# A change to a kernel

A Trainium2 kernel in raw Bass for eight cores. Each change is traced through the code before it is run; then its result is given, and at the end why.

## The inputs

From the reference program:

~~~python
D_MODEL = 1024
BATCH = 8
SEQ = 2048
DEPTH = 1
N_MEM = 256
CONV_DIM = 512
CONV_WIDTH = 31
N_HEADS = 8
N_KV_HEADS = 2
HEAD_DIM = 64
WINDOW = 128
BLOCK = 128
N_MEM_HEADS = 4
MEM_HEAD_DIM = 128
N_BUCKETS = 32
MAX_DISTANCE = 128
N_BRANCHES = 3
D_FF = int(math.ceil(8 * D_MODEL / 3 / 256)) * 256
DEEPNORM_ALPHA = (2 * DEPTH) ** 0.25
DEEPNORM_BETA = (8 * DEPTH) ** -0.25
LN_EPS = 1e-5
NEG_INF = -1e30
ATTN_Q_DIM = N_HEADS * HEAD_DIM
KV_DIM = N_KV_HEADS * HEAD_DIM
MEM_DIM = N_MEM_HEADS * MEM_HEAD_DIM
IN_WIDTHS = (2 * CONV_DIM, ATTN_Q_DIM, KV_DIM, KV_DIM, MEM_DIM, N_BRANCHES * D_MODEL)
IN_DIM = sum(IN_WIDTHS)
kernel_name = "hybrid_conv_window_gqa_memory_encoder"
def setup_inputs(seed: int = 0) -> dict:
    key = jax.random.key(seed)
    ks = jax.random.split(key, 24)
    f32 = jnp.float32
    L = DEPTH
    def nrm(k, shape, scale):
        return jax.random.normal(k, shape, f32) * scale
    beta = DEEPNORM_BETA
    return {
        "x": nrm(ks[0], (BATCH, SEQ, D_MODEL), 1.0),
        "mem": nrm(ks[1], (BATCH, N_MEM, D_MODEL), 1.0),
        "rel_bias": nrm(ks[2], (N_BUCKETS, N_HEADS), 0.5),
        "w_in": nrm(ks[3], (L, D_MODEL, IN_DIM), D_MODEL ** -0.5),
        "b_gate": nrm(ks[4], (L, N_BRANCHES * D_MODEL), 0.1),
        "conv_dw_w": nrm(ks[5], (L, CONV_WIDTH, CONV_DIM), CONV_WIDTH ** -0.5),
        "conv_dw_b": nrm(ks[6], (L, CONV_DIM), 0.02),
        "conv_ln_g": 1.0 + nrm(ks[7], (L, CONV_DIM), 0.02),
        "conv_ln_b": nrm(ks[8], (L, CONV_DIM), 0.02),
        "w_conv_out": nrm(ks[9], (L, CONV_DIM, D_MODEL), beta * CONV_DIM ** -0.5),
        "attn_sink": nrm(ks[10], (L, N_HEADS), 0.5),
        "w_attn_out": nrm(ks[11], (L, ATTN_Q_DIM, D_MODEL), beta * ATTN_Q_DIM ** -0.5),
        "w_mem_kv": nrm(ks[12], (L, D_MODEL, 2 * MEM_DIM), D_MODEL ** -0.5),
        "w_mem_out": nrm(ks[13], (L, MEM_DIM, D_MODEL), beta * MEM_DIM ** -0.5),
        "w_o": nrm(ks[14], (L, D_MODEL, D_MODEL), beta * D_MODEL ** -0.5),
        "ln1_g": 1.0 + nrm(ks[15], (L, D_MODEL), 0.02),
        "ln1_b": nrm(ks[16], (L, D_MODEL), 0.02),
        "w_ffn_in": nrm(ks[17], (L, D_MODEL, 2 * D_FF), D_MODEL ** -0.5),
        "w_ffn_out": nrm(ks[18], (L, D_FF, D_MODEL), beta * D_FF ** -0.5),
        "ln2_g": 1.0 + nrm(ks[19], (L, D_MODEL), 0.02),
        "ln2_b": nrm(ks[20], (L, D_MODEL), 0.02),
    }
~~~

## The kernel

This version passes the check below. Parts that the changes do not touch are left out, as marked.

~~~python
import math
import numpy as np
import concourse.bass as bass
import concourse.mybir as mybir
from concourse.bass_utils import run_bass_kernel_spmd
F32 = mybir.dt.float32
BF16 = mybir.dt.bfloat16
I32 = mybir.dt.int32
ALU = mybir.AluOpType
AF = mybir.ActivationFunctionType
D = 1024
T = 2048
NMEM = 256
IN_DIM = 5376
DFF = 2816
ALPHA = 2.0 ** 0.25
LN_EPS = 1e-5
KB = 1024
UW = T + 48
ORDER = (
    "wawawaawwawaaaawaawawwtamwawamtwwcmwaawuamcwtwcwawcmawcmmamcwawawcautwccamcuaacutwtwawmacmamwuwac"
    "cwcacwamccawwatwctwwacaagwaucwwacccaogmaggggcmoagacawgmccamtamgagcwoumcucwwcatwumcgacaawgcwmcaucc"
# ... lines 23 to 25 left out
class Signal(dict):
    def __init__(self, nc, name, by=1):
        super().__init__()
        self.sem, self.n, self.by = nc.alloc_semaphore(name), 0, by
    def count(self, step):
        self.n += self.by
        self[step] = (self.sem, self.n)
        return self[step]
class Queue:
    def __init__(self, eng):
        self.eng, self.reached = eng, {}
    def wait_ge(self, sem, value):
        if self.reached.get(id(sem), 0) < value:
            self.reached[id(sem)] = value
            self.eng.wait_ge(sem, value)
class Plan:
    def __init__(self, nc):
        self.steps = []
        self.full_n, self.drained_n, self.last = [0] * 8, [0] * 8, [None] * 8
        self.full_sem = [nc.alloc_semaphore(f"full_{b}") for b in range(8)]
        self.drained_sem = [nc.alloc_semaphore(f"drained_{b}") for b in range(8)]
        self.bank, self.room, self.full, self.drained, self.behind = {}, {}, {}, {}, {}
        self.split, self.next = True, 0
        self.pairs, self.singles = [0, 2], [4, 5, 6, 7]
        self.held = [False] * 8
        self.tail = None
    def add(self, *step):
        self.steps.append(step)
        self.behind[step] = self.tail
        return step
    def take(self, n):
        if self.split:
            ring = self.pairs if n == 2 else self.singles
            b = ring.pop(0)
            ring.append(b)
        else:
            self.next = (self.next + (n == 2 and self.next % 2)) % 8
            b, self.next = self.next, (self.next + n) % 8
        for i in range(n):
            assert not self.held[b + i]
            self.held[b + i] = True
        return b
    def fill(self, step, n=1, onto=None):
        b = self.take(n) if onto is None else onto
        self.bank[step] = b
        self.room[step] = [self.last[b + i] for i in range(n) if self.last[b + i]]
        self.full_n[b] += 1
        self.tail = self.full[step] = (self.full_sem[b], self.full_n[b])
        return b
    def drain(self, step, b, n=1, free=True):
        self.drained_n[b] += 1
        self.drained[step] = (self.drained_sem[b], self.drained_n[b])
        for i in range(n):
            self.last[b + i] = self.drained[step]
            self.held[b + i] = not free
    def use(self, *step, n=1):
        self.add(*step)
        self.drain(step, self.fill(step, n), n)
        return step
def make_plan(nc):
    p = Plan(nc)
    sig = {}
    def signal(name, by=1):
        sig[name] = Signal(nc, name, by)
        return sig[name]
# ... lines 91 to 104 left out
    def evac(*step):
        s = p.use(*step)
        ring["evac"] += 1
        place[s] = "ACT" if ring["evac"] % 3 else "DVE"
    def th_take(s):
        r = ring["th"] % 3
        ring["th"] += 1
        place[s], freed[s] = r, th_end[r]
        return r
    have_u, taps_due = set(), []
    def taps_pump():
        while taps_due:
            k, c = divmod(taps_due[0], 4)
            if (min(k + 1, 3), c) not in have_u:
                return
            p.add("TAPS", taps_due.pop(0))
    def taps(i):
        if i < 16:
            taps_due.append(i)
            taps_pump()
    cached = [0]
    def cache(n):
        at, cached[0] = cached[0], min(22, cached[0] + n)
        p.add("CACHE", at, cached[0])
    due = []
    def glu_gate(k, c):
        th_take(p.use("GLUG", k, c))
    def glu_a(k, c):
        s = p.use("GLUA", k, c)
        place[s] = place["GLUG", k, c]
        th_end[place[s]] = p.drained[s]
        have_u.add((k, c))
        taps_pump()
    def conv_c(k, c):
        s = p.use("CONV", k, c)
        conv.count(s)
        taps(4 * k + c + 3)
        due.append(("CONVB", k, c))
    def conv_split(k):
        split.count(p.add("SPLIT", k))
    def conv_row(k):
        p.use("ROW", k)
    def conv_bcast(k):
        p.use("BCAST", k, n=2)
    def conv_fin(k, c):
        z1.count(p.add("NORM", k, c))
        due.append(("TANH", k, c))
# ... lines 152 to 168 left out
    def scores(n, kb):
        if not (0 <= n + kb - 1 < 16 and n < 16):
            return
        s = p.use("SCORE", n, kb, n=2)
        r = ring["prob"] % 6
        ring["prob"] += 1
        place[s] = place["PMUL", n, kb] = r
        freed[s] = prob_end.get(r)
        due.append(("PMUL", n, kb))
    prob_end = {}
    def values(n):
        s = p.use("VALUE", n, n=2)
        for kb in range(3):
            if ("SCORE", n, kb) in place:
                prob_end[place["SCORE", n, kb]] = p.full[s]
    def gate0(tt, j, b):
        s = p.use("GATE", tt, j, b)
        r = ring["gb"] % 5
        ring["gb"] += 1
        place[s], freed[s] = r, gb_end[r]
    gb_end = [None] * 5
    def out0(tt, j, b):
        s = p.use("OUT", tt, j, b)
        r = place[s] = place["GATE", tt, j, b]
        if b:
            gsum.count(s)
            gb_end[r] = gsum[s]
            if b == 2:
                gb_end[place["GATE", tt, j, 0]] = gsum[s]
    def xsum_step(Q, i):
        xsum.count(p.add("XSUM", Q, i))
    def wsum_step(dp, b, behind=None):
        s = p.add("WSUM", dp, b)
        wsum.count(s)
        p.behind[s] = behind or p.behind[s]
    def straight(items):
        for f in items:
            f()
            tick()
    def glu(k, cs=range(4)):
        return [f for c in cs for f in (lambda c=c: glu_gate(k, c), lambda c=c: glu_a(k, c))]
    def qs(k):
        return [lambda h=h: evac("Q", k, h) for h in range(4)]
    def kv(k):
        return [lambda: evac("K", k), lambda: evac("V", k)]
    def qms(k):
        return [lambda h=h: evac("QM", k, h) for h in range(4)]
    def gates0(tt):
        return [f for j in range(2) for b in range(3)
                for f in (lambda j=j, b=b: gate0(tt, j, b), lambda j=j, b=b: out0(tt, j, b))]
# ... lines 219 to 232 left out
    def then(f, g):
        return lambda: (f(), g())
    for at, g in ((-12, lambda: xsum_step(0, 0)), (-9, lambda: xsum_step(0, 1)), (-6, lambda: wsum_step(1, 0)),
                  (-3, lambda: xsum_step(0, 2))):
        mains[at] = then(mains[at], g)
    def attention(n):
        v = [lambda: values(n - 1)] if n else []
        if n == 16:
            return v
        s = [lambda kb=kb: scores(n, kb) for kb in range(3)]
        return [s[0], s[1], v[0], s[2]] if n else [s[1], s[2]]
    def memory(u):
        return ([lambda: p.use("MSCORE", u, n=2)] if u < 16 else []) + ([lambda: p.use("MVALUE", u - 1, n=2)] if u else [])
    def conv_list(k):
        return ([lambda c=c: conv_c(k, c) for c in range(4)] +
                [lambda: p.use("STATS", k), lambda: conv_split(k), lambda: conv_row(k), lambda: conv_bcast(k),
                 lambda: p.add("CENTER", k, 0), lambda: p.add("CENTER", k, 2)] +
                [lambda c=c: conv_fin(k, c) for c in range(4)])
# ... lines 251 to 277 left out
    def tile_for(s):
        *at, end = tiles.pop(0)
        place[s], freed[s] = tuple(at), end
# ... lines 281 to 312 left out
        def branch(name):
            p.fill(p.add(name, u))
# ... lines 315 to 367 left out
        at = p.tail
        unit(3, 0, b, [lambda: wsum_step(3, b + 1, at)] if b < 2 else [])
    p.add("LOADWO")
    for tb in range(2):
        p.add("X", tb)
    w1sum = signal("ffn_weight_sums")
    st = signal("row_squares")
    mean = signal("row_means")
    var = signal("row_variance_terms")
    rs = signal("row_rstd")
# ... lines 378 to 384 left out
    def load_w1(u):
        if u < 44 and u not in w1_seen:
            w1_seen.add(u)
            s = p.add("W1", u)
            freed[s] = w1_end.get(u % 4)
    folded = set()
    def fold_w1(u):
        if u < 44 and u not in folded:
            folded.add(u)
            w1sum.count(p.add("W1SUM", u))
# ... lines 395 to 403 left out
    for tb in range(3, 16):
# ... lines 405 to 409 left out
    def rows_small(tb):
        s = p.add("LNS", tb)
        mean.count(s)
        var.count(s)
        rs.count(s)
    stores = []
    def store_rows():
        while stores:
            p.add("XST", stores.pop(0))
    def center(tb):
        p.add("LNC", tb)
    def scale(tb):
        ln1.count(p.add("LNR", tb))
        stores.append(tb)
    def lines(t, lo, hi):
        if lo <= t - 3 < hi:
            x1b.count(p.add("LNB", t - 3))
        if lo <= t - 4 < hi:
            p.fill(p.add("XT", t - 4))
        if lo <= t < hi:
            st.count(p.add("LNQ", t))
            rows_small(t)
        if lo <= t - 4 < hi:
            s = p.add("XTE", t - 4)
            p.drain(s, p.bank["XT", t - 4])
    def rows(t, lo, hi):
        if lo <= t - 2 < hi:
            scale(t - 2)
        if lo <= t - 1 < hi:
            center(t - 1)
    def chain(t, lo, hi):
        store_rows()
        lines(t, lo, hi)
        rows(t, lo, hi)
    def token_sums(P):
        for i in range(4):
            fsum.count(p.add("FSUM", P, i))
# ... lines 447 to 514 left out
    for tb in range(16):
# ... lines 516 to 544 left out
    def f2_part(tb, n):
        i = got.get(tb, 0)
        got[tb] = min(44, i + n)
        s = p.add("F2", tb, i, got[tb])
        if i == 0:
            p.fill(s, 2)
            p.bank["F2", tb] = p.bank[s]
            p.room["F2", tb] = p.room[s]
            p.full["F2", tb] = p.full[s]
        p.tail = p.full["F2", tb]
    def drain_f1(u, tb):
        f1(None, u, lambda: f2_part(tb, 5))
    ln2r = signal("ln2_rows")
    form = signal("w2_sums")
    asum = signal("ffn_activation_sums")
    vr2 = signal("ln2_variance")
    part2 = signal("ln2_scaled")
    cent = signal("ln2_centered")
    def load_hb(tb):
        p.add("HB", tb)
    def small(tb):
        vr2.count(p.add("L2S", tb))
        rs.count(("L2S", tb))
    def center2(tb):
        cent.count(p.add("L2C", tb))
    def scale2(tb):
        ln2r.count(p.add("L2R", tb))
        p.add("OST", tb)
        if tb < 7:
            load_hb(tb + 3)
    def f2_block(tb, hooks={}):
        cuts = sorted((44 - at, f) for at, f in hooks.items())
        for at, f in cuts:
            f2_part(tb, at - got.get(tb, 0))
            f()
        f2_part(tb, 44)
        s = p.add("L2H", tb)
        p.drain(s, p.bank["F2", tb], 2)
        st.count(p.add("L2Q", tb))
        if tb == 9:
            return [lambda: small(tb), lambda: center2(tb), lambda: scale2(tb)]
        small(tb)
        if tb == 7:
            return lambda: (center2(tb), scale2(tb))
        center2(tb)
        scale2(tb)
    def w2_sum(name, lo, hi):
        form.count(p.add(name, lo, hi))
# ... lines 593 to 599 left out
    for tb in range(3):
        load_hb(tb)
    for tb in range(8):
        rows7 = f2_block(tb, {24: lambda: f1(22, None, part="head"), 8: lambda: f1(22, None, part="second")} if tb == 7 else {})
        if tb in (1, 2):
# ... lines 605 to 615 left out
    for tb in range(11, 16):
        load_hb(tb)
    w2_sum("T1", 7, 11)
    w2_sum("T2", 0, 6)
    w2_sum("T2", 6, 11)
    def act_sum(tb, i):
        asum.count(p.add("ASUM", tb, i))
    def act_sums(tb):
        return [lambda i=i: act_sum(tb, i) for i in range(6)]
    for f in act_sums(10):
        f()
    f2_block(8)
    w2_sum("T4", 0, 6)
    todo = f2_block(9) + [lambda: w2_sum("T4", 6, 11)]
    def stats2(tb):
        vr2.count(p.add("PS", tb))
        rs.count(("PS", tb))
    def square(tb, h):
        st.count(p.add("PQ", tb, h))
    def pair_row(tb, i, parts):
        ln2r.count(p.add("PR", tb, i, parts))
        p.add("OSTP", tb, i, parts)
    def pair_rows(tb, parts=1):
        return ([lambda i=i: cent.count(p.add("PC", tb, i, parts)) for i in range(parts)] +
                [lambda i=i: pair_row(tb, i, parts) for i in range(parts)])
    def f2_pair(tb, todo, counts):
        last = tb == 14
        a, b = tb, tb + 1
        def filler(i):
            for _ in range(counts[i]):
                if todo:
                    todo.pop(0)()
        def product(name, bank=None, keep=False, read=True):
            s = p.add(name, tb)
            bk = p.fill(s, onto=bank)
            if read:
                p.drain(s, bk, free=not keep)
            return bk
        def p2():
            product("B2")
            square(a, 0)
        def p5():
            return product("B5", keep=True)
        def p3():
            product("B3", z)
            square(a, 1)
        def p7():
            product("B7", x, keep=True)
            square(b, 1)
# ... lines 665 to 674 left out
            z = p5()
        filler(3)
        if not last:
            p7()
            filler(4)
            p3()
            filler(5)
            stats2(a)
            product("B4", x)
        else:
            p3()
            filler(4)
            stats2(a)
            cent.count(p.add("PC", a, 0, 1))
            p7()
            s = p.add("B8", tb)
            p.drain(s, x)
            part2.count(p.add("PA", a))
            ln2r.count(("PA", a))
            p.add("OSTP", a, 0, 1)
            product("B4")
        square(b, 0)
        while todo:
            todo.pop(0)()
        stats2(b)
        ends["pair", tb] = p.tail
    counts = (1, 1, 2, 1, 2, 2)
    for tb in (10, 12):
        f2_pair(tb, todo + act_sums(tb + 2), counts)
        todo = pair_rows(tb) + pair_rows(tb + 1)
    f2_pair(14, todo, counts)
    for f in pair_rows(15, 2):
        f()
    return p, sig, place, freed, ends
def build_nc():
    nc = bass.Bass("TRN2", target_bir_lowering=False)
    def din(name, shape):
        return nc.dram_tensor(name, list(shape), F32, kind="ExternalInput").ap()
# ... lines 713 to 734 left out
    out_d = nc.dram_tensor("out", [T, D], F32, kind="ExternalOutput").ap()
    gexp_d = nc.dram_tensor("gexp_scratch", [8, 512], BF16, kind="Internal")
    u_d = nc.dram_tensor("u_scratch", [128, 4, T + 48], BF16, kind="Internal")
    w1b_d = nc.dram_tensor("w1_bf16_cache", [22, 128, 4, 4, 128], BF16, kind="Internal").ap()
    y_d = nc.dram_tensor("y_scratch", [T, D], F32, kind="Internal").ap()
    ARENA = nc.alloc_sbuf_tensor("arena", [128, int(203.75 * KB) // 2], BF16)
# ... lines 741 to 754 left out
    ident_bf = nc.alloc_sbuf_tensor("ident_bf", [128, 128], BF16)
    ident_f = nc.alloc_sbuf_tensor("ident_f", [128, 128], F32)
    ones_bf = nc.alloc_sbuf_tensor("ones_bf", [128, 128], BF16)
    bgate = nc.alloc_sbuf_tensor("bgate_sb", [128, 24], F32)
    dwsc = nc.alloc_sbuf_tensor("dwsc_sb", [128, 128], F32)
    ident4 = nc.alloc_sbuf_tensor("ident4", [128, 32], F32)
    cvec = nc.alloc_sbuf_tensor("cvec_sb", [128, 12], F32)
    esink8 = nc.alloc_sbuf_tensor("esink8", [128, 8], F32)
    rb33 = nc.alloc_sbuf_tensor("rb33", [32, 8], F32)
    stt = nc.alloc_sbuf_tensor("stt", [128, 4, 4], F32)
    mvt = nc.alloc_sbuf_tensor("mvt", [128, 4, 4], F32)
    hsum = nc.alloc_sbuf_tensor("hsum", [128, 2, 16], F32)
    eps_t = nc.alloc_sbuf_tensor("eps_t", [128, 3], F32)
    rs16 = nc.alloc_sbuf_tensor("rs16", [128, 32], F32)
    dnt = nc.alloc_sbuf_tensor("dnt", [128, 2, 8], F32)
    rdt = nc.alloc_sbuf_tensor("rdt", [128, 2, 8], F32)
    mdn = nc.alloc_sbuf_tensor("mdn", [128, 2, 4], F32)
    cst_s = nc.alloc_sbuf_tensor("cst_s", [128, 4, 8], F32)
    sp3 = nc.alloc_sbuf_tensor("sp3", [128, 4, 6], BF16)
    row6 = nc.alloc_sbuf_tensor("row6", [6, 512], BF16)
    msk = nc.alloc_sbuf_tensor("msk", [6, 2, 128], BF16)
    ps = nc.alloc_psum_tensor("ps", [128, 8, 512], F32)
    psb = ps[:].bitcast(BF16)
    PSTEP = ps[:].ap[0][0]
    def bank2(b):
        return ps[:, b:b + 2, :].rearrange("p a b -> p (a b)")
# ... lines 781 to 817 left out
    WSLOT = ((0, 1), (3, 2))
    xh = xT.rearrange("p (q i) k t -> p q i k t", q=2)
    SG = [V(140.5, [128, 3, 4, 512]), V(156.5, [128, 3, 4, 512])]
    WS = {(dp, b): V(o, [128, 3, 4, 128]) for dp, at in ((1, (152.5, 172.5, 193.75)), (2, (152.5, 172.5, 193.75)), (3, (48, 172.5, 51)))
# ... lines 822 to 824 left out
    ln2t = [ln1t[:, i, :] for i in range(2)]
    X1 = [V(o, [128, D], F32) for o in (8, 12, 156.5, 160.5)] + [V(68 + 4 * i, [128, D], F32) for i in range(12)]
    HB = [V((112, 58, 62)[tb % 3], [128, D], F32) for tb in range(11)] + [V(o, [128, D], F32) for o in (16, 20, 24, 28, 48.5)]
# ... lines 828 to 833 left out
    SP = [V(32 + 8.25 * i, [128, 3, 11, 128]) for i in range(2)]
    J0, J1 = V(116.5, [128, 20, 1024]), V(54, [128, 2, 1024])
    SA = V(156.5, [128, 3, 4, 512])
# ... lines 837 to 840 left out
    TU = [V(168.5 + 2 * i, [128, 512], F32) for i in range(3)]
    TG = [V(174.5 + 2 * i, [128, 512], F32) for i in range(6)]
    junk = V(201.75, [128, D])
    def tile(at):
        return (wide if at[0] == "V" else gb)[at[1]]
    def halves(P, A):
        return [A[:, P, i, 4 * j:4 * j + 4, :] for i in range(2) for j in range(2)]
    def unit_parts(u):
        n = u % 22 // 2 % 2
        return TU if u % 2 else [TG[n], TG[2 + n], TG[4], TG[5]]
    def x1_halves(u):
        return halves(u // 22, x1T)
    def hb_home(tb):
        return tb % 3 if tb < 11 else tb - 8
    def pair_cols(tb):
        c0 = (tb % 8) * 128
        return slice(c0, c0 + 128), slice(c0 + 128, c0 + 256)
    L, H = slice(0, 512), slice(512, 1024)
    def w2_blocks(lo, hi):
        return [W2[:, 11 * k + lo:11 * k + hi, 512 * n:512 * n + 512] for k in range(2) for n in range(2)]
    p, sig, place, freed, ends = make_plan(nc)
    full, drained, room, bank, behind = p.full, p.drained, p.room, p.bank, p.behind
    landed = {}
    def lands(sem, *keys, n=1):
        for key in keys:
            landed_n[id(sem)] = landed_n.get(id(sem), 0) + 16 * n
            landed[key] = (sem, landed_n[id(sem)])
    landed_n = {}
    bias_in, small_in = nc.alloc_semaphore("bias_in"), nc.alloc_semaphore("small_in")
    lands(bias_in, "bias", n=2)
    lands(small_in, "small", n=5)
    block_in = [nc.alloc_semaphore(f"block_in{i}") for i in range(16)]
    row_in = [nc.alloc_semaphore(f"row_in{i}") for i in range(16)]
# ... lines 874 to 878 left out
    for name in ("wq", "wkv", "wqm", "memt", "wmk0", "wmk1", "bias_out", "bias_rev", "wo", "ln1t0", "ln1t1", "ln2t0", "ln2t1"):
        lands(nc.alloc_semaphore(name + "_in"), name)
    taps_in = [nc.alloc_semaphore(f"taps_in{i}") for i in range(3)]
    for i in range(16):
        lands(taps_in[i % 3], ("taps", i), n=4)
    wg_in = [[nc.alloc_semaphore(f"wg_in{r}{b}") for b in range(3)] for r in range(2)]
    wout_in = [nc.alloc_semaphore(f"wout_in{r}") for r in range(2)]
# ... lines 886 to 889 left out
    cache_in = nc.alloc_semaphore("w1_cached")
    lands(cache_in, "w1_cached", n=sum(s[0] == "CACHE" for s in p.steps))
    w1_in = [nc.alloc_semaphore(f"w1_in{i}") for i in range(4)]
    for u in range(44):
        lands(w1_in[u % 4], ("w1", u))
    w2_in = [nc.alloc_semaphore(f"w2_in{i}") for i in range(11)]
    for i in range(11):
        lands(w2_in[i], ("w2", i), n=2)
    hb_in = [nc.alloc_semaphore(f"hb_in{i}") for i in range(8)]
    out_in = [nc.alloc_semaphore(f"out_in{i}") for i in range(3)]
# ... lines 900 to 912 left out
    dve_step = nc.alloc_semaphore("dve_step")
    act_step = nc.alloc_semaphore("act_step")
    pool_step = nc.alloc_semaphore("pool_step")
    def tensor_program():
        pe = Queue(nc.tensor)
        def mm(out, w, rhs, start, stop, onto=False):
            return nc.tensor.matmul(out, w, rhs, start=start, stop=stop, skip_group_check=onto)
        def wait_room(s):
            for sem, n in room[s]:
                pe.wait_ge(sem, n)
        def project(s, k, w):
            wait_room(s)
            for kc in range(8):
                if kc % 4 == 0:
                    pe.wait_ge(*landed["xt", k, kc // 4])
                ins = mm(ps[:, bank[s], :], w(kc), xT[:, k, kc, :], kc == 0, kc == 7)
            ins.then_inc(full[s][0], 1)
        def product(s, w, rhs, n, first, dst=None):
            dst = ps[:, bank[s], :] if dst is None else dst
            for j in range(n):
                ins = mm(dst, w(j), rhs(j), first and j == 0, j == n - 1, not first)
            ins.then_inc(full[s][0], 1)
        def transposes(s, src, n):
            for i in range(n):
                ins = nc.tensor.transpose(psb[:, bank[s], i * 128:(i + 1) * 128], src(i), ident_bf[:])
            ins.then_inc(full[s][0], 1)
        def branch_ready(tt, b):
            if b == 0:
                pe.wait_ge(*max(sig["conv_swish"]["SWISH", tt, c] for c in range(4)))
            elif b == 1:
                for n in range(4 * tt, 4 * tt + 4):
                    pe.wait_ge(*drained["OT", n])
            else:
                for u in range(4 * tt, 4 * tt + 4):
                    pe.wait_ge(*drained["MT", u])
            return (U0, qT, qmT)[b]
        for s in p.steps:
# ... lines 950 to 1157 left out
            elif kind in ("A1", "A2", "A3", "A4", "A5", "A6", "A7"):
                u = at[0]
                P, W = u // 22, w1s[u % 4]
# ... lines 1161 to 1202 left out
            elif kind[0] == "B" and kind[1] in "1234567":
                tb = at[0]
                a, c = pair_cols(tb)
                S = SP[tb // 2 % 2]
# ... lines 1207 to 1232 left out
    def acts_ready(q, P, j, half):
        up = 22 * P + j // 2 * 2 + 1
        done = sig["ffn_activations"]
        if j % 2 == 0:
            q.wait_ge(*(drained["A4", up] if half else done["A2", up]))
        else:
            q.wait_ge(*(done[("A3", up), 22] if half else done["A3", up]))
    def scalar_program():
        act = Queue(nc.scalar)
        steps_n = [0]
        def step(ins):
            steps_n[0] += 1
            ins.then_inc(act_step, 1)
            return act_step, steps_n[0]
        def evacuate(s, dst, src):
            if place[s] == "ACT":
                act.wait_ge(*full[s])
                nc.scalar.copy(dst, src).then_inc(drained[s][0], 1)
        def free(s):
            if freed[s] == "wide":
                act.wait_ge(*ends["wide"])
                act.wait_ge(*max(sig["conv_swish"]["SWISH", 3, c] for c in range(4)))
            elif freed[s]:
                act.wait_ge(*freed[s])
# ... lines 1257 to 1260 left out
        for s in p.steps:
            kind, *at = s
            if kind == "GLUG":
                act.wait_ge(*full[s])
                free(s)
                nc.scalar.activation(th2[place[s]], ps[:, bank[s], :], AF.Tanh, scale=0.5).then_inc(drained[s][0], 1)
            elif kind == "BIAS":
                act.wait_ge(*full[s])
# ... lines 1269 to 1287 left out
            elif kind == "SCORE":
# ... lines 1289 to 1292 left out
                flat = PTw[place[s]].rearrange("p a b -> p (a b)")
                nc.scalar.activation(flat, bank2(bank[s]), AF.Exp, scale=0.125).then_inc(drained[s][0], 1)
            elif kind == "MSCORE":
                u = at[0]
# ... lines 1297 to 1299 left out
                nc.scalar.activation(PTm[u % 2].rearrange("p a b -> p (a b)"), bank2(bank[s]), AF.Exp,
                                     scale=scale_m).then_inc(drained[s][0], 1)
            elif kind == "CONV":
                k, c = at
                act.wait_ge(*full[s])
                act.wait_ge(*full["MV", 1])
                if k:
                    act.wait_ge(*sig["conv_swish"]["SWISH", k - 1, c])
                nc.scalar.activation(cvs[c], ps[:, bank[s], :], AF.Identity, bias=cvec[:, c:c + 1]).then_inc(sig["conv_copied"].sem, 1)
                if k:
                    act.wait_ge(*full["STATS", k - 1])
# ... lines 1311 to 1317 left out
            elif kind == "TANH":
# ... lines 1319 to 1322 left out
                nc.scalar.activation(th2[place[s]], cvs[c], AF.Tanh, bias=cvec[:, 8 + c:9 + c],
                                     scale=cvec[:, 4 + c:5 + c]).then_inc(sig["conv_tanh"].sem, 1)
                act.wait_ge(*sig["conv_tanh"][s])
                nc.scalar.activation(cvs[c], cvs[c], AF.Identity, bias=cvec[:, 8 + c:9 + c],
                                     scale=cvec[:, 4 + c:5 + c]).then_inc(sig["conv_affine"].sem, 1)
            elif kind == "GATE":
                tt, j, b = at
# ... lines 1330 to 1332 left out
                nc.scalar.activation(gb[place[s]], ps[:, bank[s], :], AF.Tanh, bias=bgate[:, b * 8 + j:b * 8 + j + 1],
                                     scale=0.5).then_inc(drained[s][0], 1)
            elif kind in ("P1", "P6", "P7"):
                act.wait_ge(*full[s])
                free(s)
                nc.scalar.copy(tile(place[s]), ps[:, bank[s], :]).then_inc(drained[s][0], 1)
            elif kind in ("TH11", "TH22", "TH12"):
# ... lines 1340 to 1342 left out
                act.wait_ge(*drained[{"TH11": "P2", "TH22": "C22", "TH12": "P3"}[kind], u])
                nc.scalar.activation(buf, buf, AF.Tanh, bias=bgate[:, dc:dc + 1], scale=0.5).then_inc(sig["gate_tanh"].sem, 1)
            elif kind == "P4":
                dp, Q, b = at[0]
# ... lines 1347 to 1349 left out
                nc.scalar.activation(tile(place[s]), ps[:, bank[s], :], AF.Tanh, bias=bgate[:, dc:dc + 1],
                                     scale=0.5).then_inc(drained[s][0], 1)
            elif kind == "SILUT":
                act.wait_ge(*ends["gates"])
                act.wait_ge(*consts["eps"])
                nc.scalar.activation(dnt[:, 0, 0:1], eps_t[:, 0:1], AF.Silu)
            elif kind == "LNQ":
# ... lines 1357 to 1360 left out
                if tb:
                    act.wait_ge(*sig["row_squares"]["LNQ", tb - 1])
                nc.scalar.activation(junk, X1[tb], AF.Square, accum_out=stt[:, tb % 4, 1:2]).then_inc(sig["row_squares"].sem, 1)
            elif kind == "LNS":
                tb = at[0]
                mv, sm = mvt[:, tb % 4, :], hsum[:, 0, tb:tb + 1]
                nc.scalar.activation(mv[:, 0:1], sm, AF.Identity, scale=1.0 / D).then_inc(sig["row_means"].sem, 1)
                nc.scalar.activation(mv[:, 1:2], sm, AF.Square, scale=1.0 / D)
                act.wait_ge(*sig["row_squares"]["LNQ", tb])
                nc.scalar.activation(mv[:, 3:4], stt[:, tb % 4, 1:2], AF.Identity, bias=eps_t[:, 1:2],
                                     scale=1.0 / D).then_inc(sig["row_variance_terms"].sem, 1)
            elif kind == "LNB":
                tb = at[0]
# ... lines 1374 to 1405 left out
            elif kind == "A4" and at[0] % 2 == 0:
                T_ = unit_parts(at[0])
# ... lines 1408 to 1413 left out
            elif kind == "L2Q":
                tb = at[0]
                act.wait_ge(*drained["L2H", tb])
                nc.scalar.activation(junk, HB[tb], AF.Square, accum_out=stt[:, tb % 4, 1:2]).then_inc(sig["row_squares"].sem, 1)
            elif kind == "PQ":
                tb, h = at
                c = H if h else L
                act.wait_ge(*drained[square_after(tb, h)])
                if junk_last:
                    act.wait_ge(*junk_last)
                nc.scalar.activation(junk[:, c], HB[tb][:, c], AF.Square,
                                     accum_out=stt[:, tb % 4, 1 + h:2 + h]).then_inc(sig["row_squares"].sem, 1)
                junk_last = sig["row_squares"][s]
            elif kind == "PA":
                tb = at[0]
                act.wait_ge(*sig["ln2_centered"]["PC", tb, 0, 1])
                act.wait_ge(*sig["row_rstd"]["PS", tb])
                nc.scalar.activation(HB[tb], HB[tb], AF.Identity, scale=rs16[:, 16 + tb:17 + tb]).then_inc(sig["ln2_scaled"].sem, 1)
    def square_after(tb, h):
        if tb % 2 == 0:
            return ("B3" if h else "B2", tb)
        return ("B7" if h else "B4", tb - 1)
    def vector_program():
        dve = Queue(nc.vector)
        steps_n = [0]
        def step(ins):
            steps_n[0] += 1
            ins.then_inc(dve_step, 1)
            return dve_step, steps_n[0]
        def tt(out, a, b, op):
            return nc.vector.tensor_tensor(out=out, in0=a, in1=b, op=op)
        def stt_(out, a, scalar, b, op0, op1, total=None):
            return nc.vector.scalar_tensor_tensor(out=out, in0=a, scalar=scalar, in1=b, op0=op0, op1=op1, accum_out=total)
        def ts(out, a, s1, s2, op0, op1=None):
            if op1 is None:
                return nc.vector.tensor_scalar(out=out, in0=a, scalar1=s1, scalar2=s2, op0=op0)
            return nc.vector.tensor_scalar(out=out, in0=a, scalar1=s1, scalar2=s2, op0=op0, op1=op1)
        def evacuate(s, dst, src):
            if place[s] == "DVE":
                dve.wait_ge(*full[s])
                nc.vector.tensor_copy(dst, src).then_inc(drained[s][0], 1)
        def fold(raw, sums, last):
            B, S = (a.rearrange("p s k c -> p s (k c)") for a in (raw, sums))
            t = step(tt(S[:, 0:2, :], B[:, 1:3, :], B[:, 0:2, :], ALU.subtract))
            dve.wait_ge(*t)
            t = step(tt(S[:, 2, :], B[:, 2, :], S[:, 0, :], ALU.subtract))
            dve.wait_ge(*t)
            tt(B[:, 1, :], B[:, 3, :], S[:, 2, :], ALU.subtract).then_inc(last, 1)
        def token_sum(A, S, i, last):
            A11, A12, A21, A22 = A
            out, a, b = ((S[:, 0], A21, A22), (S[:, 1], S[:, 0], A11), (A21, A11, A21), (S[:, 2], A12, S[:, 1]))[i]
            f = "p k t -> p (k t)"
            tt(out.rearrange(f), a.rearrange(f), b.rearrange(f), ALU.subtract if i else ALU.add).then_inc(last, 1)
        def add_bank(buf, s):
            tt(buf, buf, ps[:, bank_of(s), :], ALU.add).then_inc(drained[s][0], 1)
        def bank_of(s):
            return bank[("P5", s[1]) if s[0] == "C22" else s]
# ... lines 1471 to 1475 left out
        dve.wait_ge(*landed["small"])
        ts(bgate[:], bgate[:], 0.5, None, ALU.mult).then_inc(tables.sem, 1)
        ts(cvec[:, 4:12], cvec[:, 4:12], 0.5, None, ALU.mult).then_inc(tables.sem, 1)
        var_t, split_t = {}, None
        for s in p.steps:
# ... lines 1481 to 1570 left out
            elif kind == "STATS":
# ... lines 1572 to 1576 left out
                t1 = step(ts(mv[:, 0:4], ps[:, b, 0:4], 1.0 / 512, None, ALU.mult))
                ts(ex, ps[:, b, 4:8], 1.0 / 512, LN_EPS, ALU.mult, ALU.add).then_inc(drained[s][0], 1)
                dve.wait_ge(*t1)
                t3 = step(tt(tmp, mv[:, 0:4], mv[:, 0:4], ALU.mult))
# ... lines 1581 to 1583 left out
            elif kind == "SPLIT":
                k = at[0]
                v, y, tmp = cst_s[:, 1, 0:4], cst_s[:, 0, 4:8], cst_s[:, 2, 0:4]
                dve.wait_ge(*var_t[k])
                t = step(ts(y.bitcast(I32), v.bitcast(I32), -0.5, 1597463007.0, ALU.mult, ALU.add))
                for _ in range(3):
# ... lines 1590 to 1620 left out
            elif kind == "NORM":
                k, c = at
                dve.wait_ge(*var_t[k, c])
                tt(cvs[c], cvs[c], rstdb, ALU.mult).then_inc(sig["conv_scaled"].sem, 1)
            elif kind == "SWISH":
# ... lines 1626 to 1700 left out
            elif kind == "LNR":
                tb = at[0]
                dve.wait_ge(*sig["row_rstd"]["LNS", tb])
                dve.wait_ge(*var_t["c", tb])
                dve.wait_ge(*landed["ln1t1"])
                stt_(X1[tb], X1[tb], rs16[:, tb:tb + 1], ln1t[:, 1, :], ALU.mult, ALU.add).then_inc(sig["ln1_rows"].sem, 1)
            elif kind == "A2":
                u = at[0]
# ... lines 1709 to 1727 left out
            elif kind == "T1":
# ... lines 1729 to 1731 left out
                if lo == 7:
                    pass2_done(dve)
                tt(T1[lo], B12, B11, ALU.subtract).then_inc(sig["w2_sums"].sem, 1)
            elif kind == "T3":
                lo, hi = at
                B11, B12, B21, B22 = w2_blocks(lo, hi)
                w2_ready(dve)
                dve.wait_ge(*ends["pass1"])
                tt(T3[:, lo:hi, :], B22, B12, ALU.subtract).then_inc(sig["w2_sums"].sem, 1)
            elif kind == "T2":
                lo, hi = at
# ... lines 1743 to 1745 left out
            elif kind == "T4":
                lo, hi = at
                B11, B12, B21, B22 = w2_blocks(lo, hi)
                dve.wait_ge(*sig["w2_sums"]["T2", 6, 11])
                tt(T4[:, lo:hi, :], B21, T2[:, lo:hi, :], ALU.subtract).then_inc(sig["w2_sums"].sem, 1)
            elif kind == "ASUM":
                tb, i = at
                a, b = pair_cols(tb)
                S = SP[tb // 2 % 2]
# ... lines 1755 to 1762 left out
                out, x, y = ((S[:, 0, 0:9], J0[:, 0:9, b], J0[:, 11:20, b]), (S[:, 0, 9:11], J0[:, 9:11, b], J1[:, :, b]),
                             (S[:, 1], S[:, 0], J0[:, 0:11, a]), (J0[:, 0:11, b], J0[:, 0:11, a], J0[:, 0:11, b]),
                             (S[:, 2, 0:9], J0[:, 11:20, a], S[:, 1, 0:9]), (S[:, 2, 9:11], J1[:, :, a], S[:, 1, 9:11]))[i]
                tt(out, x, y, ALU.add if i < 2 else ALU.subtract).then_inc(done.sem, 1)
            elif kind == "L2H":
                tb = at[0]
                dve.wait_ge(*full["F2", tb])
                dve.wait_ge(*landed["hb", tb])
                stt_(HB[tb], HB[tb], ALPHA, bank2(bank["F2", tb]), ALU.mult, ALU.add, hsum[:, 1, tb:tb + 1]).then_inc(drained[s][0], 1)
            elif kind == "L2S":
                tb = at[0]
# ... lines 1774 to 1778 left out
                dve.wait_ge(*t)
                stt_(mv[:, 1:2], st[:, 1:2], 1.0 / D, mv[:, 1:2], ALU.mult, ALU.subtract).then_inc(sig["ln2_variance"].sem, 1)
            elif kind == "L2C":
                tb = at[0]
                dve.wait_ge(*sig["ln2_variance"]["L2S", tb])
                for i in range(2):
                    dve.wait_ge(*landed[f"ln2t{i}"])
                stt_(HB[tb], HB[tb], mvt[:, tb % 4, 0:1], ln2t[0], ALU.subtract, ALU.mult).then_inc(sig["ln2_centered"].sem, 1)
            elif kind == "L2R":
                tb = at[0]
                dve.wait_ge(*sig["row_rstd"]["L2S", tb])
                dve.wait_ge(*sig["ln2_centered"]["L2C", tb])
                stt_(HB[tb], HB[tb], rs16[:, 16 + tb:17 + tb], ln2t[1], ALU.mult, ALU.add).then_inc(sig["ln2_rows"].sem, 1)
            elif kind in ("B1", "B2", "B3", "B4", "B5", "B6", "B7", "B8"):
                tb = at[0]
                a, b = tb, tb + 1
                X, c = HB[a if kind in ("B1", "B2", "B6", "B3") else b], L if kind in ("B1", "B2", "B4", "B8") else H
                first = kind in ("B1", "B5", "B6", "B8") or (kind == "B4" and tb < 14)
                sums = {"B2": hsum[:, 1, a:a + 1], "B3": mvt[:, a % 4, 3:4], "B7": mvt[:, b % 4, 3:4], "B4": hsum[:, 1, b:b + 1]}
                of = ("B7", tb) if kind == "B8" else s
                dve.wait_ge(*full[of])
                if first:
                    dve.wait_ge(*landed["hb", b if kind in ("B5", "B4", "B8") else a])
                else:
                    dve.wait_ge(*drained[{"B2": "B1", "B3": "B6", "B7": "B5", "B4": "B8"}[kind], tb])
                stt_(X[:, c], X[:, c], ALPHA if first else 1.0, ps[:, bank[of], :], ALU.mult, ALU.add,
                     sums.get(kind)).then_inc(drained[s][0], 1)
            elif kind == "PS":
                tb = at[0]
                st, mv = stt[:, tb % 4, :], mvt[:, tb % 4, :]
                dve.wait_ge(*drained[square_after(tb, 0)])
                dve.wait_ge(*drained[square_after(tb, 1)])
                t = step(ts(mv[:, 0:1], hsum[:, 1, tb:tb + 1], mv[:, 3:4], 1.0 / D, ALU.add, ALU.mult))
                var_t["m", tb] = t
                dve.wait_ge(*t)
                t4 = step(stt_(mv[:, 1:2], mv[:, 0:1], mv[:, 0:1], eps_t[:, 0:1], ALU.mult, ALU.subtract))
                for h in range(2):
                    dve.wait_ge(*sig["row_squares"]["PQ", tb, h])
                t5 = step(ts(st[:, 3:4], st[:, 1:2], st[:, 2:3], 1.0 / D, ALU.add, ALU.mult))
                dve.wait_ge(*t4)
                dve.wait_ge(*t5)
                tt(mv[:, 1:2], st[:, 3:4], mv[:, 1:2], ALU.subtract).then_inc(sig["ln2_variance"].sem, 1)
            elif kind == "PC":
                tb, i, parts = at
                n = D // parts
                c = slice(i * n, i * n + n)
                dve.wait_ge(*var_t["m", tb])
                stt_(HB[tb][:, c], HB[tb][:, c], mvt[:, tb % 4, 0:1], ln2t[0][:, c], ALU.subtract, ALU.mult).then_inc(
                    sig["ln2_centered"].sem, 1)
            elif kind == "PR":
                tb, i, parts = at
                n = D // parts
                c = slice(i * n, i * n + n)
                dve.wait_ge(*sig["row_rstd"]["PS", tb])
                dve.wait_ge(*sig["ln2_centered"]["PC", tb, i, parts])
                stt_(HB[tb][:, c], HB[tb][:, c], rs16[:, 16 + tb:17 + tb], ln2t[1][:, c], ALU.mult, ALU.add).then_inc(
                    sig["ln2_rows"].sem, 1)
    def w2_ready(q):
        for i in range(11):
            q.wait_ge(*landed["w2", i])
    def pass2_done(q):
        q.wait_ge(*ends["pass2"])
        q.wait_ge(*sig["ffn_activations"]["A3", 43])
        q.wait_ge(*drained["A4", 43])
    def gpsimd_program():
        pool = Queue(nc.gpsimd)
        steps_n = [0]
        def step(ins):
            steps_n[0] += 1
            ins.then_inc(pool_step, 1)
            return pool_step, steps_n[0]
        def load(key, dst, src):
            nc.gpsimd.dma_start(out=dst, in_=src).then_inc(landed[key][0], 16)
        def load_glu(c, i):
            load(("glu", c, i), wglu[:, c, i], w_glu_d[:, c, i])
        def load_xt(k):
            for h in range(2):
                load(("xt", k, h), xT[:, k, 4 * h:4 * h + 4, :], xt_d[:, k, 4 * h:4 * h + 4, :])
        def power(out, v):
            return nc.gpsimd.tensor_tensor(out=out, in0=v, in1=eps_t[:, 2:3], op=ALU.pow)
# ... lines 1859 to 1865 left out
        nc.gpsimd.memset(eps_t[:, 2:3], -0.5)
        nc.gpsimd.memset(eps_t[:, 1:2], 4.0 * LN_EPS).then_inc(consts.sem, 1)
        t = step(nc.gpsimd.memset(msk[:], 1.0))
        for i, (bs, cm) in enumerate(((2, -1), (-3, 1))):
# ... lines 1870 to 1872 left out
        ins.then_inc(consts.sem, 1)
        nc.gpsimd.memset(ones_bf[:], 1.0).then_inc(consts.sem, 1)
        nc.gpsimd.memset(U0[:, :, 0:32], 0.0)
        nc.gpsimd.memset(U0[:, :, T + 32:UW], 0.0).then_inc(consts.sem, 1)
        nc.gpsimd.memset(vaug[:, :, :, 64:65], 1.0).then_inc(consts.sem, 1)
        nc.gpsimd.memset(vm129[:, :, :, 128:129], 1.0).then_inc(consts.sem, 1)
        pool.wait_ge(*landed["glu", 0, 1])
        load_glu(0, 0)
# ... lines 1881 to 1886 left out
        for s in p.steps:
# ... lines 1888 to 1931 left out
            elif kind == "OUT" and at[2]:
# ... lines 1933 to 1938 left out
                out = first if b == 1 else merged[0][:, j, q * 512:(q + 1) * 512]
                nc.gpsimd.tensor_tensor(out=out, in0=first, in1=gb[place[s]], op=ALU.add).then_inc(sig["gate_sum"].sem, 1)
            elif kind in ("GT11", "GT12", "GT21", "GT22") and at[0][2]:
                dp, Q, b = at[0]
# ... lines 1943 to 1945 left out
                pool.wait_ge(*(drained if b == 1 else sig["gate_sum"])[by])
                pool.wait_ge(*drained[s])
                tt = 2 * Q + i
                out = acc if b == 1 else merged[dp][:, j, tt * 512:(tt + 1) * 512]
                nc.gpsimd.tensor_tensor(out=out, in0=acc, in1=tile(place[s]), op=ALU.add).then_inc(sig["gate_sum"].sem, 1)
            elif kind == "LNS":
                tb = at[0]
                mv = mvt[:, tb % 4, :]
                pool.wait_ge(*sig["row_variance_terms"][s])
                t = step(nc.gpsimd.tensor_tensor(out=mv[:, 1:2], in0=mv[:, 3:4], in1=mv[:, 1:2], op=ALU.subtract))
                pool.wait_ge(*t)
                power(rs16[:, tb:tb + 1], mv[:, 1:2]).then_inc(sig["row_rstd"].sem, 1)
            elif kind in ("L2S", "PS"):
                tb = at[0]
                pool.wait_ge(*sig["ln2_variance"][s])
                power(rs16[:, 16 + tb:17 + tb], mvt[:, tb % 4, 1:2]).then_inc(sig["row_rstd"].sem, 1)
            elif kind == "A2" and at[0] % 2:
                u = at[0]
                pool.wait_ge(*drained[s])
                pool.wait_ge(*sig["silu"]["A6", u - 1])
                pool.wait_ge(*ends["ffn"])
                nc.gpsimd.tensor_tensor(out=actT[u % 22 // 2 * 2][:, 0:512], in0=unit_parts(u)[0], in1=unit_parts(u - 1)[0],
                                        op=ALU.mult).then_inc(sig["ffn_activations"].sem, 1)
            elif kind == "A3" and at[0] % 2:
                u = at[0]
                j = actT[u % 22 // 2 * 2 + 1]
                up, gate = unit_parts(u), unit_parts(u - 1)
                pool.wait_ge(*drained["A5", u])
                pool.wait_ge(*sig["silu"]["A4", u - 1])
                pool.wait_ge(*ends["ffn"])
                nc.gpsimd.tensor_tensor(out=j[:, 512:1024], in0=up[2], in1=gate[2], op=ALU.mult).then_inc(sig["ffn_activations"].sem, 1)
                pool.wait_ge(*drained[s])
                pool.wait_ge(*sig["silu"]["S12", u - 1])
                nc.gpsimd.tensor_tensor(out=j[:, 0:512], in0=up[1], in1=gate[1], op=ALU.mult).then_inc(sig["ffn_activations"].sem, 1)
            elif kind == "PA":
                tb = at[0]
                pool.wait_ge(*sig["ln2_scaled"][s])
                nc.gpsimd.tensor_tensor(out=HB[tb], in0=HB[tb], in1=ln2t[1], op=ALU.add).then_inc(sig["ln2_rows"].sem, 1)
    def sync_program():
        sp = Queue(nc.sync)
        def move(key, dst, src):
            nc.sync.dma_start(out=dst, in_=src).then_inc(landed[key][0], 16)
        move("bias", rb33[:], rbp_d)
        move("bias", oh, onehot_d)
        move("small", rv, relvalid_d.partition_broadcast(8).rearrange("p a b -> p (a b)"))
        move("small", bgate[:], bgate_d)
        move("small", dwsc[:], dwsc_d)
        move("small", cvec[:], cvec_d)
        move("small", esink8[:], sinkp_d.partition_broadcast(128).rearrange("p a b -> p (a b)"))
        for s in p.steps:
# ... lines 1996 to 2053 left out
            elif kind == "HB":
# ... lines 2055 to 2065 left out
                    sp.wait_ge(*landed["OST", tb - 3])
                else:
                    pass2_done(sp)
                move(("hb", tb), HB[tb], y_d[tb * 128:(tb + 1) * 128, :])
            elif kind == "OST":
                tb = at[0]
                sp.wait_ge(*sig["ln2_rows"]["L2R", tb])
                move(s, out_d[tb * 128:(tb + 1) * 128, :], HB[tb])
            elif kind == "OSTP":
                tb, i, parts = at
                n = D // parts
                c = slice(i * n, i * n + n)
                sp.wait_ge(*sig["ln2_rows"][("PA", tb) if tb == 14 else ("PR", tb, i, parts)])
                move(s, out_d[tb * 128:(tb + 1) * 128, c], HB[tb][:, c])
        for sem in out_in:
            sp.wait_ge(sem, landed_n[id(sem)])
    tensor_program()
    scalar_program()
    vector_program()
    gpsimd_program()
    sync_program()
    return nc
def _t5_bucket_np(rel):
    half, max_exact = 16, 8
    base = np.where(rel > 0, half, 0)
    n = np.abs(rel)
    nf = np.maximum(n, 1).astype(np.float32)
    large = max_exact + (np.log(nf / np.float32(max_exact)) / np.float32(math.log(128 / max_exact))
                         * np.float32(half - max_exact)).astype(np.int32)
    large = np.minimum(large, half - 1)
    return base + np.where(n < max_exact, n, large)
def _consts():
    j = np.arange(512)
    rel = j - 255
    valid = (np.abs(rel) <= 128) & (j < 511)
    bucket = _t5_bucket_np(rel.astype(np.int32))
    onehot = np.zeros((32, 512), np.float32)
    onehot[bucket[valid], j[valid]] = 1.0
    relvalid = valid.astype(np.float32)[None, :]
    return onehot, relvalid
# ... lines 2106 to 2145 left out
def kernel(**inputs):
    in_maps = prepare_inputs(inputs)
    nc = build_nc()
    res = run_bass_kernel_spmd(nc, in_maps, core_ids=list(range(8)))
    return np.stack([np.asarray(r["out"], np.float32) for r in res.results], 0)
~~~

## The check

Each version is built for the chip and then run in the instruction-level simulator with its race detector on. The run must end, and the outputs must be finite and agree with the reference within bounds. A version can fail by a data race, a semaphore race, a deadlock, NaN or inf, wrong values, a read of memory that it has not written, or a refusal by the build. The simulator fills memory that was never written with NaN and refuses most reads of bytes that still belong to an earlier tile. The race detector takes semaphore waits and drains, with what follows from them, as order. Queue order serves between TensorE's matmuls and transposes, except in the row-tile case below; on another engine it does not order a compute instruction's write after an earlier compute instruction's read, whatever the distance. It also counts as data races, when nothing orders them, two engines on one PSUM bank and 32-partition quadrant, reads included; two matmuls from different row tiles of one tiling mode into one bank and quadrant; and two Pool instructions in which different Q7 cores both read or both write the same 16 partitions, the cores being counted from each operand's start partition. A wait on an engine's compute instruction covers its earlier compute instructions. Most reads of SBUF or PSUM bytes last written under another tensor's name are refused, padding included.

## Change 1, to the kernel above

~~~diff
--- before.py
+++ after.py
@@ -627,9 +627,12 @@
     f2_block(8)
     w2_sum("T4", 0, 6)
     todo = f2_block(9) + [lambda: w2_sum("T4", 6, 11)]
+    def pair_root(tb):
+        vr2.count(p.add("PV", tb))
+        rs.count(("PV", tb))
     def stats2(tb):
-        vr2.count(p.add("PS", tb))
-        rs.count(("PS", tb))
+        p.add("PS", tb)
+        pair_root(tb)
     def square(tb, h):
         st.count(p.add("PQ", tb, h))
     def pair_row(tb, i, parts):
@@ -684,14 +687,16 @@
         else:
             p3()
             filler(4)
-            stats2(a)
+            p.add("PS", a)
             cent.count(p.add("PC", a, 0, 1))
+            pair_root(a)
+            for i in range(2):
+                part2.count(p.add("PA", a, i))
+                ln2r.count(("PA", a, i))
+                p.add("OSTP", a, i, 2)
             p7()
             s = p.add("B8", tb)
             p.drain(s, x)
-            part2.count(p.add("PA", a))
-            ln2r.count(("PA", a))
-            p.add("OSTP", a, 0, 1)
             product("B4")
         square(b, 0)
         while todo:
@@ -1425,10 +1430,11 @@
                                      accum_out=stt[:, tb % 4, 1 + h:2 + h]).then_inc(sig["row_squares"].sem, 1)
                 junk_last = sig["row_squares"][s]
             elif kind == "PA":
-                tb = at[0]
+                tb, i = at
+                c = H if i else L
                 act.wait_ge(*sig["ln2_centered"]["PC", tb, 0, 1])
-                act.wait_ge(*sig["row_rstd"]["PS", tb])
-                nc.scalar.activation(HB[tb], HB[tb], AF.Identity, scale=rs16[:, 16 + tb:17 + tb]).then_inc(sig["ln2_scaled"].sem, 1)
+                act.wait_ge(*sig["row_rstd"]["PV", tb])
+                nc.scalar.activation(HB[tb][:, c], HB[tb][:, c], AF.Identity, scale=rs16[:, 16 + tb:17 + tb]).then_inc(sig["ln2_scaled"].sem, 1)
     def square_after(tb, h):
         if tb % 2 == 0:
             return ("B3" if h else "B2", tb)
@@ -1810,14 +1816,17 @@
                 dve.wait_ge(*drained[square_after(tb, 1)])
                 t = step(ts(mv[:, 0:1], hsum[:, 1, tb:tb + 1], mv[:, 3:4], 1.0 / D, ALU.add, ALU.mult))
                 var_t["m", tb] = t
-                dve.wait_ge(*t)
+            elif kind == "PV":
+                tb = at[0]
+                st, mv = stt[:, tb % 4, :], mvt[:, tb % 4, :]
+                dve.wait_ge(*var_t["m", tb])
                 t4 = step(stt_(mv[:, 1:2], mv[:, 0:1], mv[:, 0:1], eps_t[:, 0:1], ALU.mult, ALU.subtract))
                 for h in range(2):
                     dve.wait_ge(*sig["row_squares"]["PQ", tb, h])
                 t5 = step(ts(st[:, 3:4], st[:, 1:2], st[:, 2:3], 1.0 / D, ALU.add, ALU.mult))
                 dve.wait_ge(*t4)
                 dve.wait_ge(*t5)
-                tt(mv[:, 1:2], st[:, 3:4], mv[:, 1:2], ALU.subtract).then_inc(sig["ln2_variance"].sem, 1)
+                ts(mv[:, 1:2], st[:, 3:4], mv[:, 1:2], None, ALU.subtract).then_inc(sig["ln2_variance"].sem, 1)
             elif kind == "PC":
                 tb, i, parts = at
                 n = D // parts
@@ -1829,7 +1838,7 @@
                 tb, i, parts = at
                 n = D // parts
                 c = slice(i * n, i * n + n)
-                dve.wait_ge(*sig["row_rstd"]["PS", tb])
+                dve.wait_ge(*sig["row_rstd"]["PV", tb])
                 dve.wait_ge(*sig["ln2_centered"]["PC", tb, i, parts])
                 stt_(HB[tb][:, c], HB[tb][:, c], rs16[:, 16 + tb:17 + tb], ln2t[1][:, c], ALU.mult, ALU.add).then_inc(
                     sig["ln2_rows"].sem, 1)
@@ -1955,7 +1964,7 @@
                 t = step(nc.gpsimd.tensor_tensor(out=mv[:, 1:2], in0=mv[:, 3:4], in1=mv[:, 1:2], op=ALU.subtract))
                 pool.wait_ge(*t)
                 power(rs16[:, tb:tb + 1], mv[:, 1:2]).then_inc(sig["row_rstd"].sem, 1)
-            elif kind in ("L2S", "PS"):
+            elif kind in ("L2S", "PV"):
                 tb = at[0]
                 pool.wait_ge(*sig["ln2_variance"][s])
                 power(rs16[:, 16 + tb:17 + tb], mvt[:, tb % 4, 1:2]).then_inc(sig["row_rstd"].sem, 1)
@@ -1978,9 +1987,10 @@
                 pool.wait_ge(*sig["silu"]["S12", u - 1])
                 nc.gpsimd.tensor_tensor(out=j[:, 0:512], in0=up[1], in1=gate[1], op=ALU.mult).then_inc(sig["ffn_activations"].sem, 1)
             elif kind == "PA":
-                tb = at[0]
+                tb, i = at
+                c = H if i else L
                 pool.wait_ge(*sig["ln2_scaled"][s])
-                nc.gpsimd.tensor_tensor(out=HB[tb], in0=HB[tb], in1=ln2t[1], op=ALU.add).then_inc(sig["ln2_rows"].sem, 1)
+                nc.gpsimd.tensor_tensor(out=HB[tb][:, c], in0=HB[tb][:, c], in1=ln2t[1][:, c], op=ALU.add).then_inc(sig["ln2_rows"].sem, 1)
     def sync_program():
         sp = Queue(nc.sync)
         def move(key, dst, src):
@@ -2075,7 +2085,7 @@
                 tb, i, parts = at
                 n = D // parts
                 c = slice(i * n, i * n + n)
-                sp.wait_ge(*sig["ln2_rows"][("PA", tb) if tb == 14 else ("PR", tb, i, parts)])
+                sp.wait_ge(*sig["ln2_rows"][("PA", tb, i) if tb == 14 else ("PR", tb, i, parts)])
                 move(s, out_d[tb * 128:(tb + 1) * 128, c], HB[tb][:, c])
         for sem in out_in:
             sp.wait_ge(sem, landed_n[id(sem)])
~~~

### Trace

1. The hunks, in order.
 - Plan, `stats2`: step "PS" is now only an add; a new step "PV" carries the counts of `vr2` (ln2_variance) and `rs` (row_rstd).
 - Plan, `f2_pair` with `last`: `stats2(a)` becomes PS, PC, PV for row block 14. PA becomes two half steps with `part2`, `ln2r` and an OSTP of 2 parts each, all moved ahead of `p7()` and B8.
 - ACT, PA: works on columns 0–511 or 512–1023 of HB[14] and waits on row_rstd of PV.
 - DVE, PS/PV: the body is cut after the mean; the last `tt` becomes `ts` with a pointer scalar, on `mvt` and `stt`.
 - DVE, PR: the row_rstd key is renamed to PV.
 - Pool, power: the kind is renamed to PV.
 - Pool, PA: half columns of HB[14] and `ln2t[1]`.
 - SP, OSTP: the ln2_rows key is ("PA", tb, i).

2. Counts of the split. `vr2.count(p.add("PV", tb))` and `rs.count(("PV", tb))` each count once per PV. DVE increments ln2_variance once, on the final `ts` of PV. Pool increments row_rstd once, on `power`. PS no longer increments either, and the plan no longer counts it. Six row blocks (10 to 15) give six counts and six increments, in plan order on both engines. These balance.

3. Do any readers still use the old key ["PS", tb]? PR uses `sig["row_rstd"]["PV", tb]`, ACT's PA uses `["PV", tb]`, and Pool's wait is `sig["ln2_variance"][s]` with s a PV step. No printed lookup of a PS count remains.

4. Is the new `ts(mv[:, 1:2], st[:, 3:4], mv[:, 1:2], None, ALU.subtract)` legal and equal? It computes in0 minus the scalar: E[x²] minus (mean² − eps), as the `tt` did. The scalar is a [128,1] fp32 operand, which the Trainium skill's VectorE page allows (scalar operands). All operands start at partition 0. Both t4 (writer of mv column 1) and t5 (writer of st column 3) are waited for just before it. The output is the scalar's own column, one element per partition. Closed by `dve.wait_ge(*t4)` and `dve.wait_ge(*t5)`.

5. The mean across the PS/PV cut. PS stores `var_t["m", tb] = t`; PV waits on `var_t["m", tb]` before reading mv[:, 0:1]; PC waits on the same entry. For 14, column 2 of `mvt` is used (14 % 4), as before. The mean is ordered in every reader.

6. Block pairs 10 and 12, and block 15. `stats2` adds PS then PV, and PC comes later through `pair_rows`. In DVE order PV performs `dve.wait_ge(*sig["row_squares"]["PQ", tb, h])` for both halves before PC rewrites HB[tb]. So ACT's reads of HB[tb] for the squares are finished before PC. This holds for 10, 11, 12, 13 and 15.

7. Block 14: the plan prints `p3()`, `filler(4)`, `p.add("PS", a)`, `cent.count(p.add("PC", a, 0, 1))`, `pair_root(a)`. `p3` adds B3 and then `square(a, 1)`, that is PQ(14, 1). `todo` for this pair has four items (PC, PR of 12 and of 13). The printed `counts` 1, 1, 2, 1 would use them by filler(3); some filler calls lie in left-out lines of `f2_pair`. Any remaining item would be a PC or PR of 12 or 13.

8. Question: what orders PC(14), a whole-row write of HB[14], after PQ(14, 0) and PQ(14, 1), which read it? ACT's PQ reads `HB[tb][:, c]` after `act.wait_ge(*drained[square_after(tb, h)])`; `square_after(14, 1)` is ("B3", 14). So PQ(14, 1) starts only once B3 has completed on DVE.

9. DVE after B3, in its own order. PS waits on `drained[("B2", 14)]` and `drained[("B3", 14)]`, both DVE's own increments, then runs a [128,1] `ts`. PC waits on `var_t["m", 14]`, again DVE's own step. Then `stt_(HB[tb][:, c], HB[tb][:, c], mvt..., ln2t[0]...)` with parts = 1 writes columns 0 to 1023. The row_squares waits now sit in PV, after PC in the queue. Before the change they were inside PS, ahead of PC; moving PC between the halves removed that order.

10. Could another wait supply it? PQ(14, 1) cannot start until B3 is complete, so only a wait executed by DVE after B3 could cover it. A leftover filler PC or PR of 13 would wait on the mean, row_rstd of 13 or ln2_centered of 13; those chains lead back to PQ(13), not PQ(14, 1). Lines at the head of DVE's step loop are left out; the printed branches hold no ACT wait, and `behind` refers to bank fills by TensorE, which do not follow PQ. The order is absent in the printed code. The Trainium skill's overview calls engines independent processors, synchronized only by semaphores, so nothing else holds DVE back.

11. The effect in time. After B3, ACT squares 512 columns while DVE needs one tiny `ts` and then starts PC. The Trainium skill's ScalarE page gives an immediate-operand ACTIVATE about 186 ns plus 0.833 ns per element, about 613 ns here, so an overlap is plausible. PQ(14, 1) may then square centered and scaled values, which would also spoil rstd. Values could be wrong, but the unordered read and write exist on every schedule.

12. The remaining places: the half PA on ACT. PA(14, i) waits on PC(14) and on row_rstd of PV(14). ACT writes 512 columns; Pool waits on `sig["ln2_scaled"][s]` for that half and adds `ln2t[1][:, c]`. ACT's second half touches the other columns. Two counts in `part2`, two increments. No conflict.

13. ln2_rows, shared by DVE (PR) and Pool (PA). PR(13) precedes PC(14) on DVE, and PA follows PC(14) through ACT. PR(15, i) waits on row_rstd of PV(15), whose `power` follows both PA additions on Pool, and a wait on it covers them. So the values are met by the counted increments only. SP's OSTP key `("PA", tb, i)` exists for i = 0, 1, and columns use n = 512. The landing entries for OSTP are in left-out lines; the same three-field form serves ("OSTP", 15, i, 2).

14. Deadlock? ACT's queue at PA(14, 0) waits for PV(14), which needs PQ(14, 0) and PQ(14, 1), both earlier on ACT. Pool's `power` needs only PV(14). B7 then follows on DVE, with no wait on PA. The cycle does not arise.

15. Weighing: every renamed key, count and half slice agrees, and the only fault found is PC(14) writing HB[14] on DVE while PQ(14, 1) on ACT may still read it. It is unordered on every schedule, so the race detector is expected to report it ahead of any wrong value. The forecast is a data race on HB[14].

Verdict before the run: it fails with a data race (chance of passing: 4 in 100).

### Result

The version failed with a data race.

~~~text
RaceCondition: Single-core race (core 0)
WRITE(arena) without proper synchronization with prior op READ(arena) which is Activation instruction #676, but this WRITE is only synchronized with Activation instructions through #675.
Prior Instruction I-8169 : ACT Activation out=[dt.bfloat16@arena_set+103296:[[104320, 128], [1, 512]], dt.float32@stt_set+9:[[16, 128], [1, 1]]] in=[dt.float32@arena_set+7168:[[52160, 128], [1, 512]], 0, 1, 0] func=ActivationFunctionType.Square  update:S[row_squares]++1
Current Instruction I-10510 : DVE TensorScalarPtr out=[dt.float32@arena_set+7168:[[52160, 128], [1, 1024]]] in=[dt.float32@arena_set+7168:[[52160, 128], [1, 1024]], dt.float32@mvt_set+8:[[16, 128], [1, 1]], dt.float32@arena_set+49600:[[52160, 128], [1, 1024]]] op0=AluOpType.subtract reverse0=False op1=AluOpType.mult reverse1=False apply_transpose=False is_tensor_scalar_addr=False is_scalar_tensor_tensor=True is_tensor_tensor_scan=False negate_second_output=False  update:S[ln2_centered]++1
~~~

## Trying a fix

Steps 8 to 10 found this fault. Activation #676 reads HB[14] columns 0 to 511 (arena_set+7168) and writes stt_set+9, so it is PQ(14, 0), the first half; I-10510 is PC(14), covered only through #675. PC has to wait for both halves.

~~~diff
--- before.py
+++ after.py
@@ -1833,4 +1833,6 @@
                 c = slice(i * n, i * n + n)
                 dve.wait_ge(*var_t["m", tb])
+                for h in range(2):
+                    dve.wait_ge(*sig["row_squares"]["PQ", tb, h])
                 stt_(HB[tb][:, c], HB[tb][:, c], mvt[:, tb % 4, 0:1], ln2t[0][:, c], ALU.subtract, ALU.mult).then_inc(
                     sig["ln2_centered"].sem, 1)
~~~

PC(14) now starts after both ACT squares of HB[14]. No count changes, and for the other blocks PV has already reached these values, so the waits add nothing. PQ(14, 0) and PQ(14, 1) need only B2, B3 and earlier ACT work, so no cycle forms. The remaining risk is a fault hidden behind the first: the halved PA stores, whose landing entries are left out, or the ln2_rows counts shared by DVE and Pool. Both look sound. Chance of passing: 90 in 100.

The patched version passed the check.

The run confirms that the added order removes the reported race and that no other fault shows in the simulator; it was not run on a chip. The patch cures the fault and keeps the split halves of PA. It gives up PC(14) running beside the squares, an overlap that the in-place write never allowed. Calling `pair_root(a)` ahead of the PC line would also give the order, through PV's own waits.

## Why change 1 failed

The deciding rule is the check's: only semaphore waits and drains, with what follows from them, order one engine's write after another engine's read. DVE's waits for B2, B3 and the mean are waits on its own work and say nothing of ACT. Before the change the row_squares waits stood inside PS, which the plan adds ahead of PC for block 14, and they protected the in-place write.

A chip could be harmed: the overview page says the engines run in parallel and unsynchronized access to the same memory is a real hazard. A Square reading centered values would spoil the variance. Not run.

The trace in hindsight. The forecast of the trace was right, and steps 8 to 10 decided it. Step 10 says "only a wait executed by DVE after B3 could cover it", which holds for PQ(14, 1). The pair reported is PQ(14, 0), which step 8 named in its question but steps 10, 11 and 15 dropped for PQ(14, 1). Step 15's "the only fault found is PC(14) writing HB[14] on DVE while PQ(14, 1) on ACT may still read it" is too narrow: PQ(14, 0) is unordered as well, and the patched version waits for both. Steps 7 and 10 rested on left-out lines of `f2_pair` and the DVE loop; the message settles that they hold no covering wait. Step 10's "the printed branches hold no ACT wait" is too broad as worded: the printed PV branch waits on row_squares, and what the argument needs is that the branches DVE runs between B3 and PC(14) hold none. The overlap in step 11 was not run on a chip.

To carry over. When a step is split and another engine's wait moves into the later part, list every instruction now issued between the parts. Check that each is still ordered after the other engine's accesses that the wait covered, where both touch the same bytes and at least one of the two writes, or where both touch one PSUM bank and 32-partition quadrant, reads included.
